# A change to a kernel

A Trainium2 kernel in raw Bass for eight cores. Each change is traced through the code before it is run; then its result is given, and at the end why.

## The inputs

From the reference program:

~~~python
D_MODEL = 1024
BATCH = 8
SEQ = 2048
DEPTH = 2
DEC_BATCH = 128
DEC_SEQ = 8
PAST_LEN = 16384
PAGE_SIZE = 128
N_MIXERS = 2
POOL_WINDOWS = (2, 4, 8, 16)
N_POOL_GROUPS = len(POOL_WINDOWS)
POOL_GROUP = D_MODEL // N_POOL_GROUPS
POOL_BUF = max(POOL_WINDOWS) - 1
CHUNK = 128
D_SGU = D_MODEL
N_SGU_GROUPS = 4
SGU_GROUP = D_SGU // N_SGU_GROUPS
D_FF = 4 * D_MODEL
EPS = 1e-6
N_POOL_LAYERS = (DEPTH + 1) // 2
N_SGU_LAYERS = DEPTH // 2
kernel_name = "pool_sgu_hybrid_decode_step"
def setup_inputs(seed: int = 0) -> dict:
    key = jax.random.key(seed)
    ks = jax.random.split(key, 24)
    f32 = jnp.float32
    nrm = lambda k, s, scale: jax.random.normal(k, s, f32) * scale
    return {
        "x_prompt": nrm(ks[0], (BATCH, SEQ, D_MODEL), 1.0),
        "x_sample": nrm(ks[1], (DEC_BATCH, DEC_SEQ, D_MODEL), 1.0),
        "c_prompt": nrm(ks[2], (BATCH, D_MODEL), 1.0),
        "c_sample": nrm(ks[3], (DEC_BATCH, D_MODEL), 1.0),
        "state_pool": nrm(ks[4], (N_POOL_LAYERS, DEC_BATCH, POOL_BUF, D_MODEL), 1.0),
        "norm_g": 1.0 + nrm(ks[5], (DEPTH, 2, D_MODEL), 0.05),
        "w_ada": nrm(ks[6], (DEPTH, D_MODEL, 6 * D_MODEL), 0.5 * D_MODEL ** -0.5),
        "b_ada": nrm(ks[7], (DEPTH, 6 * D_MODEL), 0.01),
        "w_pool": nrm(ks[8], (N_POOL_LAYERS, N_POOL_GROUPS, POOL_GROUP, POOL_GROUP), POOL_GROUP ** -0.5),
        "pool_scale": 1.0 + nrm(ks[9], (N_POOL_LAYERS, D_MODEL), 0.05),
        "sgu_w_in": nrm(ks[10], (N_SGU_LAYERS, D_MODEL, 2 * D_SGU), D_MODEL ** -0.5),
        "sgu_b_in": nrm(ks[11], (N_SGU_LAYERS, 2 * D_SGU), 0.01),
        "sgu_ln_g": 1.0 + nrm(ks[12], (N_SGU_LAYERS, D_SGU), 0.05),
        "sgu_ln_b": nrm(ks[13], (N_SGU_LAYERS, D_SGU), 0.01),
        "sgu_w_sp": nrm(ks[14], (N_SGU_LAYERS, N_SGU_GROUPS, CHUNK, CHUNK), CHUNK ** -0.5),
        "sgu_b_sp": 1.0 + nrm(ks[15], (N_SGU_LAYERS, N_SGU_GROUPS, CHUNK), 0.05),
        "sgu_w_out": nrm(ks[16], (N_SGU_LAYERS, D_SGU, D_MODEL), D_SGU ** -0.5),
        "mlp_w1": nrm(ks[17], (DEPTH, D_MODEL, D_FF), D_MODEL ** -0.5),
        "mlp_w2": nrm(ks[18], (DEPTH, D_FF, D_MODEL), D_FF ** -0.5),
        "final_g": 1.0 + nrm(ks[19], (D_MODEL,), 0.05),
    }
~~~

## The kernel

This version passes the check below. Parts that the changes do not touch are left out, as marked.

~~~python
import numpy as np
import concourse.bass as bass
import concourse.mybir as mybir
from concourse.bass_utils import run_bass_kernel_spmd
F32 = mybir.dt.float32
BF16 = mybir.dt.bfloat16
ALU = mybir.AluOpType
AF = mybir.ActivationFunctionType
D = 1024
NDC = 8
TP = 2048
TS = 128
T = TP + TS
NSEQ = 17
DFF = 4096
EPS = 1e-6
GR = [(0, 384), (384, 512), (896, 512), (1408, 384), (1792, 384)]
HW = T + 16 * len(GR)
SC = 2128
NRING = 6
NSQ = 9
GS = 5
RING = [(("ada", 0, 2), 0), (("ada", 0, 3), 1), (("wpool", 0, 0), 2), (("ada", 0, 4), 3), (("ada", 0, 5), 4),
# ... lines 24 to 34 left out
PIECES = [k for (k, s) in RING]
SLOT = dict(RING)
def pack_pieces(w_ada, w_pool, w_in, w_out, w1, w2):
    out = np.zeros((len(PIECES), 128, 4096), np.float32)
    src = {"ada": lambda l, a: w_ada[l][:, a * 512:(a + 1) * 512], "w1": lambda l, a: w1[l][:, a * 512:(a + 1) * 512],
           "w2": lambda l, a: w2[l][a * 512:(a + 1) * 512, :], "inu": lambda l, a: w_in[:, a * 512:(a + 1) * 512],
           "inv": lambda l, a: w_in[:, D + a * 512:D + (a + 1) * 512], "out": lambda l, a: w_out[:, a * 512:(a + 1) * 512],
           "wpool": lambda l, a: w_pool.reshape(1024, 256)}
    for i, (w, l, a) in enumerate(PIECES):
        blk = src[w](l, a)
        k = blk.shape[0] // 128
        m = blk.reshape(k, 128, blk.shape[1]).transpose(1, 0, 2).reshape(128, -1)
        out[i, :, 0:m.shape[1]] = m
    return out
class Signal:
    def __init__(self, nc, name, book, step=1):
        self.h = nc.alloc_semaphore(name)
        self.name = name
        self.book = book
        self.step = step
        self.n = 0
    def up(self, *key):
        self.n += self.step
        self.book[(self.name,) + key] = self.n
        return self.h
    def at(self, *key):
        if self.book["counted"]:
            return self.book[(self.name,) + key]
        return self.book.get((self.name,) + key, 1)
def last_reader(key):
    w, l, a = key
    if w == "ada":
        return ("ada", l, a)
    if w in ("w1", "w2"):
        g = GS if (l, a) == (0, 0) else 4
        return ("up", l, a, g, 3) if w == "w1" else ("dn", l, a, g, 7)
    if w == "inv":
        return ("gv", 4, 2, a)
    return ({"inu": "gu", "out": "ot"}[w], 4, a * 4 + 3)
def weave(na, nb):
    j = 0
    for i in range(na):
        yield 0, i
        while j < nb and (j + 1) * na <= (i + 1) * nb:
            yield 1, j
            j += 1
def steps(l):
    return [(b, g) for b in range(8) for g in ((4, 1, 2, 0, 3) if l == 1 and b == 7 else range(5))]
ASLOT = {}
# ... lines 84 to 88 left out
def build(book):
    nc = bass.Bass("TRN2", target_bir_lowering=False)
    def din(name, shape):
        return nc.dram_tensor(name, list(shape), F32, kind="ExternalInput")
    def dout(name, shape):
        return nc.dram_tensor(name, list(shape), F32, kind="ExternalOutput")
# ... lines 95 to 112 left out
    def sb(name, shape, dt):
        return nc.alloc_sbuf_tensor(name, list(shape), dt)
# ... lines 115 to 133 left out
    ps = [nc.alloc_psum_tensor("ps%d" % i, [128, 512], F32).ap() for i in range(8)]
    arb = arf.bitcast(BF16)
    sqf = sqt.bitcast(F32)
    def arF(lo, n):
        return arf[:, lo // 4:lo // 4 + n]
    def arB(lo, n):
        return arb[:, lo // 2:lo // 2 + n]
    def bcast(ap, *dims):
        return bass.AP(ap.tensor, ap.offset, [list(ap.ap[0])] + [list(d) for d in dims])
    V0, BIAS, WSPO, BINV, STMP = 16384, 24576, 28672, 30720, 32768
    bias = arF(BIAS, 1024).rearrange("p (c t) -> p c t", t=128)
    wsp = arB(WSPO, 1024).rearrange("p (g k t) -> p g k t", g=4, k=2)
    binv = arB(BINV, 1024)
    PSZ = 528 * 4 * 2
    WW, HH, H3, DS = V0, V0 + 4096, V0 + 9984, V0 + 14080
    GX = 6144
    VN, VPS, VBU, VFG, VBA, VLG, VLB, VCT, VRV, VCW = 0, 32, 40, 48, 56, 152, 160, 168, 304, 368
    def vcol(c, n=1):
        return vecs[:, c:c + n]
    def mod_bc(l, v, dc0, ndc):
        base = modT[:, l, v, dc0, 1:2]
        if ndc == 1:
            return bcast(base, [1, 16], [0, 8])
        return bcast(base, [NSEQ, ndc], [1, 16], [0, 8])
    def mcol(l, v, dc):
        return modT[:, l, v, dc, 0:1]
    def hb(g):
        return GR[g][0] + 16 * (g + 1)
    def pv(key, b):
        return ring[SLOT[key]].rearrange("p (a b) -> p a b", b=b)
    def pool_w(kind, k):
        return ring[3].rearrange("p (q a b) -> p q a b", q=2, b=256)[:, kind, k, :]
    def poolsum(g):
        o2 = V0 + (g % 2) * 2 * PSZ
        o4 = o2 + PSZ
        return arB(o2, 4 * 528).rearrange("p (c t) -> p c t", t=528), arB(o4, 4 * 528).rearrange("p (c t) -> p c t", t=528)
    def ubuf(g):
        n = GR[g][1]
        return arB(8192 * (g % 2), 8 * n).rearrange("p (f t) -> p f t", t=n)
    def hidden(l, b, g):
        n = GR[min(g, 4)][1]
        return arB(4096 * ASLOT[l, b, g], 4 * n).rearrange("p (f t) -> p f t", t=n)
    def up_cols(l, b, g):
        if (l, b) == (0, 0) and g >= 4:
            return (hb(4), 256, 0) if g == 4 else (SC, 128, 256)
        return hb(g), GR[g][1], 0
    def cols(tag):
        if tag == "ms":
            return TP, 128
        if tag == "f3":
            return GR[3][0], 256
        if tag == "fr":
            return GR[3][0] + 256, 128
        if tag == "m4":
            return GR[4][0], 256
        return GR[int(tag[1])]
    SUMMED = ("g0", "g1", "g2", "g3", "n0", "g4", "n1", "n2", "f4", "f1")
    INBANK = SUMMED + ("f2", "f0", "f3", "fr")
    SHARED = {"f2": (6, 7), "f0": (4, 5, 6, 7)}
    RBUF = {"p0": 0, "p1": 1, "m0": 0, "p2": 1, "m1": 0, "m2": 1, "p3": 0, "p4": 1, "m3": 0, "m4": 1, "ms": 0,
            "n3": 1, "n4": 0, "f2": 1, "f0": 0}
    ACCUM = {t: i % 4 for i, t in enumerate(SUMMED)}
    NORMBANK = 7
    def sig(name):
        return Signal(nc, name, book)
    def dma(name):
        return Signal(nc, name, book, 16)
# ... lines 201 to 206 left out
    tail_out, last_out, new_out, y_out = dma("tail_out"), dma("last_out"), dma("new_out"), dma("y_out")
    v_out = {"P": dma("vP_out"), "S": dma("vS_out")}
    acc = sig("acc")
    silu_d = sig("silu_done")
# ... lines 211 to 236 left out
    vn_d = sig("v_normed")
    mixb_d = sig("mix_biased")
    uv_d = sig("uv_done")
    vo_d = sig("v_scaled")
# ... lines 241 to 244 left out
    def tensor(pe):
        held = [None] * 8
        turn, nturn = [0], [7]
        def bank(b, freed, *key):
            if held[b] is not None:
                was, k = held[b]
                pe.wait_ge(was.h, was.at(*k))
            held[b] = (freed, key)
            return ps[b]
        def next_bank(name, freed, *key):
            b = turn[0]
            turn[0] = (b + 1) % nturn[0]
            book[("bank",) + name] = b
            return bank(b, freed, *key)
        def need_piece(key):
            s = ring_in[SLOT[key]]
            pe.wait_ge(s.h, s.at(key))
        def stat(tag):
            t0, n = cols(tag)
            last = z_d if tag in INBANK else ln_d
            if tag in ("f1", "f0"):
                book[("bank", "st", tag)] = 6
                p = bank(6, y_d, tag, 3 if tag == "f0" else 7)
            elif tag in ("f3", "fr"):
                p = next_bank(("st", tag), y_d, tag, 7)
            elif tag[0] == "f":
                p = bank(NORMBANK, y_d, tag, max(d for d in range(8) if d not in SHARED.get(tag, ())))
            elif tag in INBANK:
                p = bank(NORMBANK, smod_d, "root") if tag == "g4" else bank(NORMBANK, z_d, tag, 3)
            else:
                p = bank(NORMBANK, last, tag)
            if tag in SUMMED:
                pe.wait_ge(add_d.h, add_d.at(tag, 7))
                pe.matmul(p[:, 0:n], ones, sqt[:, 4096:4096 + n], start=True, stop=True).then_inc(acc.up("st", tag), 1)
                return
            if tag == "p0":
                pe.wait_ge(const_d.h, const_d.at("ones"))
            for dc in range(NDC):
                pe.wait_ge(sq_d.h, sq_d.at(tag, dc))
                si = book.get(("sq", tag, dc), 0)
                ins = pe.matmul(p[:, 0:n], ones, sqt[:, si * 512:si * 512 + n], start=(dc == 0), stop=(dc == 7))
            ins.then_inc(acc.up("st", tag), 1)
        def ada(l, a):
            key = ("ada", l, a)
            p = next_bank(key, mod_d, l, a, "sum")
            need_piece(key)
            if (l, a) == (0, 2):
                pe.wait_ge(silu_d.h, silu_d.at("c"))
            for jj in range(4):
                for dc in range(NDC):
                    ins = pe.matmul(p[:, jj * 32:jj * 32 + NSEQ], pv(key, 512)[:, dc, jj * 128:(jj + 1) * 128], siluT[:, dc, :],
                                    start=(dc == 0), stop=(dc == 7))
            ins.then_inc(acc.up(*key), 1)
        def busy(k):
            b = turn[0]
            turn[0] = (b + 1) % 7
            if held[b] is not None:
                was, kk = held[b]
                pe.wait_ge(was.h, was.at(*kk))
            held[b] = None
            for _ in range(k):
                pe.matmul(ps[b], ones, bcast(ones, [0, 4], [1, 128]), start=True, stop=True)
# ... lines 307 to 345 left out
        def up(l, b, g, fc):
            key = ("w1", l, b)
            c0, n, a0 = up_cols(l, b, g)
            p = next_bank(("up", l, b, g, fc), relu_d, l, b, g, fc)
            if fc == 0:
                need_piece(key)
                if b == 0 and g == GS:
                    pe.wait_ge(smod_d.h, smod_d.at(0, 1, 2))
                elif b == 0 and l == 1 and g == 4:
                    pe.wait_ge(smod_d.h, smod_d.at(1, 1, 2))
            for dc in range(NDC):
                if b == 0 and fc == 0 and g < GS:
                    if l == 0 and dc % 2:
                        pe.wait_ge(affv_d.h, affv_d.at("m%d" % g, dc))
                    else:
                        pe.wait_ge(affa_d.h, affa_d.at("mn"[l] + "%d" % g, dc))
                ins = pe.matmul(p[:, 0:n], pv(key, 512)[:, dc, fc * 128:(fc + 1) * 128], hT[:, dc, c0:c0 + n],
                                start=(dc == 0), stop=(dc == 7))
            ins.then_inc(acc.up("up", l, b, g, fc), 1)
# ... lines 365 to 397 left out
        def tab():
            p = next_bank(("tab",), tab_d, "bias", 7)
            for gi in range(4):
                pe.wait_ge(tab_d.h, tab_d.at("wsp", gi))
                ins = pe.matmul(p[:, gi * 128:(gi + 1) * 128], ones, wsp[:, gi, 0, :], start=True, stop=True)
            ins.then_inc(acc.up("tab"), 1)
# ... lines 404 to 417 left out
        def gv(g, tt, hf):
            key = ("inv", 1, hf)
            c0 = hb(g) + tt * 128
            p = next_bank(("gv", g, tt, hf), v_d, g, tt, hf)
            if g == 0 and tt == 0:
                need_piece(key)
                s = binv_in
                pe.wait_ge(s.h, s.at("b"))
                pe.wait_ge(const_d.h, const_d.at("first"))
            for dc in range(NDC):
                pe.matmul(p, hT[:, dc, c0:c0 + 128], pv(key, 512)[:, dc, :], start=(dc == 0), stop=False)
            pe.matmul(p, first, binv[:, hf * 512:(hf + 1) * 512], start=False, stop=True).then_inc(acc.up("gv", g, tt, hf), 1)
        def mx(g, cc):
            t0, n = GR[g]
            p = next_bank(("mx", g, cc), uv_d, g, cc)
            for tt in range(n // 128):
                if cc == 0:
                    pe.wait_ge(vn_d.h, vn_d.at(g, tt))
                kk = 1 if t0 + tt * 128 >= TP else 0
                c0 = hb(g) + tt * 128
                ins = pe.matmul(p[:, tt * 128:(tt + 1) * 128], hT[:, cc, c0:c0 + 128], wsp[:, cc // 2, kk, :], start=True, stop=True)
            ins.then_inc(acc.up("mx", g, cc), 1)
        def ot(g, dco):
            key = ("out", 1, dco // 4)
            n = GR[g][1]
            name = ("ot", g, dco)
            p = next_bank(name, st_d if g == 4 else x_d, *name)
            if dco % 4 == 0:
                need_piece(key)
            for cc in range(NDC):
                if dco == 0:
                    pe.wait_ge(uv_d.h, uv_d.at(g, cc))
                ins = pe.matmul(p[:, 0:n], pv(key, 512)[:, cc, (dco % 4) * 128:(dco % 4 + 1) * 128], ubuf(g)[:, cc, :],
                                start=(cc == 0), stop=(cc == 7))
            ins.then_inc(acc.up(*name), 1)
        def two(f, a, g, *js):
            for j in js:
                f(0, a, g, j)
# ... lines 456 to 535 left out
        up(0, 1, 1, 0)
        stat("ms")
        up(0, 1, 1, 1)
        for d in range(4):
# ... lines 540 to 543 left out
        dn(0, 1, 0, 4)
        dn(0, 1, 0, 5)
        up(0, 1, 1, 3)
        for d in range(0, 4, 2):
            dn(0, 0, GS, d)
            dn(0, 0, GS, d + 1)
            dn(0, 1, 0, 6 + d // 2)
        ada(1, 0)
        for d in range(4, 8):
            dn(0, 0, GS, d)
        for b, g in steps(0)[7:]:
            pb, pg = (b, g - 1) if g else (b - 1, 4)
            for kind, i in weave(4, 8):
                if kind == 0:
                    up(0, b, g, i)
                    if b == 7 and (g, i) in ((2, 3), (3, 3)):
                        stat("g%d" % (g - 2))
                else:
                    dn(0, pb, pg, i)
            if 1 <= b <= 6 and g in (1, 3) and (b, g) != (1, 1):
                ada(1, 2 * (b - 1) + (g == 3))
            if (b, g) == (6, 4):
                tab()
        for kind, i in weave(8, 8):
            if kind == 0:
                gu(0, i)
            else:
                dn(0, 7, 4, i)
        for tt in range(3):
            gv(0, tt, 0)
            gv(0, tt, 1)
            if tt == 1:
                stat("g2")
        for g in range(1, 5):
            nt = GR[g][1] // 128
            for kind, i in weave(7 + nt, 8):
                if kind == 1:
                    mx(g - 1, i)
                elif i < 8:
                    gu(g, i)
                    if g > 1 and i == 7:
                        stat("n%d" % (g - 2))
                else:
                    gv(g, i - 8, 0)
                    gv(g, i - 8, 1)
            gv(g, nt - 1, 0)
            gv(g, nt - 1, 1)
            for d in range(8):
                ot(g - 1, d)
                if g < 3 and d == 3:
                    stat("g%d" % (g + 2))
        for kind, i in weave(8, 4):
            if kind == 0:
                mx(4, i)
            else:
                up(1, 0, 0, i)
        stat("n3")
        for kind, i in weave(4, 8):
            if kind == 0:
                up(1, 0, 1, i)
            else:
                ot(4, i)
        for g in (2, 3):
            for kind, i in weave(4, 8):
                if kind == 0:
                    up(1, 0, g, i)
                    if (g, i) == (2, 2):
                        stat("n4")
                else:
                    dn(1, 0, g - 2, i)
        for kind, i in weave(4, 16):
            if kind == 0:
                up(1, 0, 4, i)
            else:
                dn(1, 0, 2 + i // 8, i % 8)
        prev = (0, 4)
        for b, g in steps(1)[5:-1]:
            if (b, g) == (7, 4):
                turn[0], nturn[0] = turn[0] % 6, 6
            for kind, i in weave(4, 8):
                if kind == 0:
                    up(1, b, g, i)
                    if b == 7 and (g, i) in ((2, 2), (0, 1)):
                        stat({2: "f4", 0: "f1"}[g])
                else:
                    dn(1, prev[0], prev[1], i)
            prev = (b, g)
        up(1, 7, 3, 0)
        for d in range(8):
            dn(1, 7, 0, d)
            if d == 2:
                stat("f2")
        for fc in range(1, 4):
            up(1, 7, 3, fc)
        stat("f0")
        for d in range(8):
            dn(1, 7, 3, d, 0)
        for d in range(6):
            dn(1, 7, 3, d, 1)
# ... lines 643 to 646 left out
    TILES = [(g, tt) for g in range(5) for tt in range(GR[g][1] // 128)]
    VTURN = TILES[:14] + ["smod"] + TILES[14:]
    def vslot(who):
        return V0 + 4096 * (VTURN.index(who) % 2)
    def scalar(act):
        slots = [None] * NSQ
        turn = [0]
        def claim(lo, hi, freed, *key):
            done = []
            for i in range(lo, hi):
                if slots[i] is not None and slots[i] not in done:
                    was, k = slots[i]
                    act.wait_ge(was.h, was.at(*k))
                    done.append(slots[i])
                slots[i] = (freed, key)
        def sq(tag, *dcs):
            t0, n = cols(tag)
            kind, g = tag[0], tag[1]
            for dc in dcs:
                if kind == "p":
                    if dc == 0:
                        s = x_in[int(g)]
                        act.wait_ge(s.h, s.at("x"))
                elif tag == "ms":
                    act.wait_ge(x_d.h, x_d.at("sp", dc // 4))
                elif kind == "m":
# ... lines 673 to 696 left out
        def root(tag):
# ... lines 698 to 703 left out
            if tag in RBUF:
                ri = RBUF[tag]
                if rheld[ri] is not None:
                    was, k = rheld[ri]
                    act.wait_ge(was.h, was.at(*k))
                rheld[ri] = {"ms": (smod_d, (0, 1, 0)), "n4": (smod_d, (1, 1, 0))}.get(tag, (z_d, (tag, 3)))
                if tag not in SHARED:
                    o = rstd[ri][:, 0:n]
# ... lines 712 to 715 left out
            act.activation(out=o, in_=o, func=AF.Exp, scale=-0.5).then_inc(root_d.up(tag), 1)
        def aff(tag, *dcs):
            g = int(tag[1])
            n = 256 if g == 4 else GR[g][1]
            l = int(tag[0] == "n")
            for dc in dcs:
                hs = hT[:, dc, hb(g):hb(g) + n]
                act.wait_ge(z_d.h, z_d.at(tag, dc // 2))
                if g == 0 and dc % 4 == 0:
                    act.wait_ge(mod_d.h, mod_d.at(l, 8 + dc // 4, "gain"))
                    act.wait_ge(mod_d.h, mod_d.at(l, 6 + dc // 4, "sum"))
                act.activation(out=hs, in_=hs, func=AF.Identity, bias=mcol(l, 3, dc), scale=mcol(l, 4, dc)).then_inc(affa_d.up(tag, dc), 1)
# ... lines 728 to 742 left out
        def hid(l, b, g, fc):
            _, n, a0 = up_cols(l, b, g)
            av = hidden(l, b, g)[:, fc, a0:a0 + n]
            act.wait_ge(relu_d.h, relu_d.at(l, b, g, fc))
            act.activation(out=av, in_=av, func=AF.Square).then_inc(hid_d.up(l, b, g, fc), 1)
        def both(l, b, g, *fcs):
            for fc in fcs:
                relu(l, b, g, fc)
                hid(l, b, g, fc)
        def gelu_u(g, fc):
            n = GR[g][1]
            act.wait_ge(acc.h, acc.at("gu", g, fc))
            if fc == 0:
                act.wait_ge(acc.h, acc.at(*(("dn", 0, 7, 2 + 2 * g, 7) if g < 2 else ("ot", g - 2, 7))))
            act.activation(out=ubuf(g)[:, fc, :], in_=ps[book.get(("bank", "gu", g, fc), 0)][:, 0:n], func=AF.Gelu, bias=vcol(VBU + fc),
                           scale=1.0).then_inc(u_d.up(g, fc), 1)
        def gelu_v(g, tt):
            i = VTURN.index((g, tt))
            for hf in range(2):
                act.wait_ge(acc.h, acc.at("gv", g, tt, hf))
                if hf == 0:
                    if i < 2:
                        act.wait_ge(tab_d.h, tab_d.at("wsp", 3))
                    elif VTURN[i - 2] == "smod":
                        act.wait_ge(smod_d.h, smod_d.at(1, 0, 2))
                    else:
                        act.wait_ge(vn_d.h, vn_d.at(*VTURN[i - 2]))
                act.activation(out=arF(vslot((g, tt)) + hf * 2048, 512), in_=ps[book.get(("bank", "gv", g, tt, hf), 0)],
                               func=AF.Gelu).then_inc(v_d.up(g, tt, hf), 1)
        def gain(tag, dc):
            t0, n = cols(tag)
            xs = xT[:, dc, t0:t0 + n]
            act.wait_ge(sq_d.h, sq_d.at(tag, dc))
            act.activation(out=xs, in_=xs, func=AF.Identity, scale=vcol(VFG + dc)).then_inc(gain_d.up(tag, dc), 1)
# ... lines 777 to 800 left out
        sq("m2", 0)
        aff("m0", 0, 2)
        aff("m1", 0, 2)
        sq("m2", 1, 2)
        aff("m0", 4, 6)
        aff("m1", 4, 6)
        sq("m2", 3, 4, 5, 6, 7)
        both(0, 0, 0, 0, 1)
# ... lines 809 to 813 left out
        for i in range(4):
            sq("p3", 2 + i)
            aff("m2", 2 * i)
        sq("p3", 6, 7)
        relu(0, 0, 0, 3)
# ... lines 819 to 840 left out
        sq("m4", 0)
        aff("m3", 0, 2, 4, 6)
        sq("m4", *range(1, 8))
        root("m4")
        both(0, 0, 2, 2)
        aff("m4", 0, 2, 4, 6)
        both(0, 0, 2, 3)
        both(0, 0, 3, *range(4))
        both(0, 0, 4, *range(4))
        both(0, 1, 0, 0, 1, 2)
        act.wait_ge(hist_d.h, hist_d.at("d", 3))
        sq("ms", *range(8))
        both(0, 1, 0, 3)
        relu(0, 1, 1, 0)
        root("ms")
        hid(0, 1, 1, 0)
        both(0, 1, 1, 1, 2)
# ... lines 858 to 875 left out
        for g in range(1, 5):
            for fc in range(8):
# ... lines 878 to 880 left out
                if g > 2:
                    aff("n%d" % (g - 3), fc)
                if g < 3 and fc > 1:
                    sq("g%d" % (g + 2), *((0, 1), (2, 3), (4,), (5,), (6,), (7,))[fc - 2])
# ... lines 885 to 888 left out
            if g == 4:
                aff("n2", *range(8))
            for dc in range(8 if g == 4 else 6):
                sq("n%d" % (g - 1), dc)
# ... lines 893 to 896 left out
        for fc in range(4):
            aff("n3", 2 * fc, 2 * fc + 1)
            both(1, 0, 1, fc)
            sq("n4", 2 * fc, 2 * fc + 1)
        both(1, 0, 2, 0, 1, 2)
        root("n4")
        both(1, 0, 2, 3)
        for fc in range(4):
            both(1, 0, 3, fc)
            aff("n4", 2 * fc, 2 * fc + 1)
        both(1, 0, 4, *range(4))
        for b, g in steps(1)[5:-1]:
# ... lines 909 to 939 left out
    def vector(dve):
        pend = [None]
        def z(tag, *ds):
            t0, n = cols(tag)
            if int(tag[1]) == 4:
                n = 256
            R = ps[NORMBANK] if tag in INBANK else rstd[RBUF[tag]]
            c0 = hb(int(tag[1]))
            for d in ds:
                if d == 0:
                    dve.wait_ge(root_d.h, root_d.at(tag))
                dve.tensor_tensor(out=hT[:, 2 * d:2 * d + 2, c0:c0 + n], in0=xT[:, 2 * d:2 * d + 2, t0:t0 + n],
                                  in1=bcast(R[:, 0:n], [0, 2], [1, n]), op=ALU.mult).then_inc(z_d.up(tag, d), 1)
        def halo(g):
            n = GR[g][1]
            a, b = hb(g) + n - 16, hb(g + 1) - 16
            dve.wait_ge(z_d.h, z_d.at("p%d" % g, 3))
            dve.tensor_copy(out=hT[:, :, b:b + 16], in_=hT[:, :, a:a + 16]).then_inc(z_d.up("halo", g), 1)
        def aff(tag, *dcs):
            g = int(tag[1])
            n = 256 if g == 4 else GR[g][1]
            l, vA, vS = (0, 4, 3) if tag[0] == "m" else (1, 1, 0)
            for dc in dcs:
                hs = hT[:, dc, hb(g):hb(g) + n]
                dve.wait_ge(z_d.h, z_d.at(tag, dc // 2))
                if g == 0 and dc % 4 < 2:
                    dve.wait_ge(mod_d.h, mod_d.at(l, 2 * vA + dc // 4, "gain"))
                    dve.wait_ge(mod_d.h, mod_d.at(l, 2 * vS + dc // 4, "sum"))
                dve.tensor_scalar(out=hs, in0=hs, scalar1=mcol(l, vA, dc), scalar2=mcol(l, vS, dc), op0=ALU.mult,
                                  op1=ALU.add).then_inc(affv_d.up(tag, dc), 1)
# ... lines 970 to 1003 left out
        def ada_all(l, a):
            ada(l, a, "sum")
            if a // 2 in (1, 4) or (l, a // 2) == (0, 2):
                ada(l, a, "gain")
        def xpm(g, *dcos):
            t0, n = GR[g][0], (GR[g][1] if g < 4 else 256)
            for dco in dcos:
                xs = xT[:, dco, t0:t0 + n]
                p = ps[book.get(("bank", "pm", g, dco), 0)]
                dve.wait_ge(acc.h, acc.at("pm", g, dco))
                if g == 0 and dco % 4 == 0:
                    dve.wait_ge(mod_d.h, mod_d.at(0, 4 + dco // 4, "gain"))
                dve.scalar_tensor_tensor(out=xs, in0=p[:, 0:n], scalar=mcol(0, 2, dco), in1=xs, op0=ALU.mult,
                                         op1=ALU.add).then_inc(x_d.up("pm", g, dco), 1)
        stmp = [0]
        added = [None, None]
        def flush():
            if pend[0] is not None:
                done, name, dco, so = pend[0]
                pend[0] = None
                xs = xT[:, dco, TP:T]
                dve.wait_ge(st_d.h, st_d.at(*done))
                dve.tensor_tensor(out=xs, in0=xs, in1=arF(so, 128), op=ALU.add).then_inc(x_d.up(*name), 1)
        def resid(kind, l, vG, dco, g, *rest, part=None):
            name = (kind,) + rest + (g, dco) + (() if part is None else (part,))
            p = ps[book.get(("bank",) + name, 0)]
            t0, n = GR[min(g, 4)]
            s0 = 0
            if g == GS:
                n = 0
            elif g == 4:
                n = 256
                s0 = 256
                if (kind, rest) == ("dn", (0, 0)):
                    s0 = None
            else:
                s0 = None
            if part is not None:
                t0, n = ((t0, 256), (t0 + 256, 128))[part]
            dve.wait_ge(acc.h, acc.at(*name))
            if (kind, rest, g) in (("dn", (0, 0), 0), ("ot", (), 0), ("dn", (1, 0), 0)) and dco % 4 == 0:
                dve.wait_ge(mod_d.h, mod_d.at(l, 2 * vG + dco // 4, "sum"))
            if n:
                xs = xT[:, dco, t0:t0 + n]
                dve.scalar_tensor_tensor(out=xs, in0=p[:, 0:n], scalar=mcol(l, vG, dco), in1=xs, op0=ALU.mult,
                                         op1=ALU.add).then_inc(x_d.up(*name), 1)
            if s0 is not None:
                i = stmp[0]
                stmp[0] = 1 - i
                so = STMP + 512 * i
                if added[i] is not None:
                    dve.wait_ge(x_d.h, x_d.at(*added[i]))
                added[i] = (kind + "s",) + name[1:]
                dve.tensor_tensor(out=arF(so, 128).rearrange("p (b t) -> p b t", t=8), in0=p[:, s0:s0 + 128].rearrange("p (b t) -> p b t", t=8),
                                  in1=mod_bc(l, vG, dco, 1), op=ALU.mult).then_inc(st_d.up(*name), 1)
            flush()
            if s0 is not None:
                pend[0] = (name, (kind + "s",) + name[1:], dco, so)
        def xdn(l, b, g, *dcos, part=None):
            for dco in dcos:
                resid("dn", l, 5, dco, g, l, b, part=part)
            if g >= 4 and dcos[-1] == 7:
                flush()
        def smod(l, k, i):
            tag, off = {(0, 1): ("ms", V0), (1, 0): ("g4", vslot("smod")), (1, 1): ("n4", vslot(TILES[15]))}[l, k]
            vA, vS = (1, 0) if k == 0 else (4, 3)
            tmp = arF(off, 1024).rearrange("p (c t) -> p c t", t=128)
            t4 = arF(off, 1024).rearrange("p (c b t) -> p c b t", c=8, t=8)
            if i == 0:
                R = R1s if tag == "g4" else (rstd[RBUF[tag]][:, 0:128] if tag == "ms" else rstd[RBUF[tag]][:, 256:384])
                dve.wait_ge(root_d.h, root_d.at(tag))
                if tag == "g4":
                    dve.wait_ge(smod_d.h, smod_d.at("root"))
                    dve.wait_ge(vn_d.h, vn_d.at(*TILES[12]))
                if tag == "n4":
                    dve.wait_ge(v_out["P"].h, v_out["P"].at("v"))
                dve.tensor_tensor(out=tmp, in0=xT[:, :, TP:T], in1=bcast(R, [0, 8], [1, 128]), op=ALU.mult).then_inc(smod_d.up(l, k, 0), 1)
            elif i == 1:
                dve.wait_ge(smod_d.h, smod_d.at(l, k, 0))
                dve.tensor_tensor(out=t4, in0=t4, in1=mod_bc(l, vA, 0, 8), op=ALU.mult).then_inc(smod_d.up(l, k, 1), 1)
            else:
                dve.wait_ge(smod_d.h, smod_d.at(l, k, 1))
                dve.tensor_tensor(out=hT[:, :, SC:SC + 128].rearrange("p c (b t) -> p c b t", t=8), in0=t4, in1=mod_bc(l, vS, 0, 8),
                                  op=ALU.add).then_inc(smod_d.up(l, k, 2), 1)
        dSf = arB(DS, 1024).rearrange("p (c t) -> p c t", t=8)
        Hf = arB(HH, 8 * 16 * 23).rearrange("p (c j) -> p c j", j=23)
        H4 = arB(HH, 8 * 16 * 23).rearrange("p (c b j) -> p c b j", c=8, j=23)
        h32 = arF(H3, 1024).rearrange("p (c t) -> p c t", t=128)
        h4 = arF(H3, 1024).rearrange("p (c b t) -> p c b t", c=8, t=8)
        S2 = sqt[:, 0:96 * 23].rearrange("p (c j) -> p c j", j=23)
        S4 = sqt[:, 2560:2560 + 64 * 23].rearrange("p (c j) -> p c j", j=23)
        def hist(i):
            if i == "x":
                dve.wait_ge(rootc_d.h, rootc_d.at("p4"))
                dve.wait_ge(acc.h, acc.at("pm", 3, 7))
                dve.tensor_tensor(out=h32, in0=xT[:, :, TP:T], in1=bcast(R1s, [0, 8], [1, 128]), op=ALU.mult).then_inc(hist_d.up("x"), 1)
            elif i == "a":
                dve.wait_ge(hist_d.h, hist_d.at("x"))
                dve.tensor_tensor(out=h4, in0=h4, in1=mod_bc(0, 1, 0, 8), op=ALU.mult).then_inc(hist_d.up("a"), 1)
            elif i == "s":
                dve.wait_ge(hist_d.h, hist_d.at("a"))
                dve.wait_ge(mod_d.h, mod_d.at(0, 1, "sum"))
                dve.tensor_tensor(out=h4, in0=h4, in1=mod_bc(0, 0, 0, 8), op=ALU.add).then_inc(hist_d.up("s"), 1)
            elif i == "c":
                dve.wait_ge(hist_in.h, hist_in.at("h"))
                dve.wait_ge(hist_d.h, hist_d.at("s"))
                dve.tensor_copy(out=H4[:, :, :, 15:23], in_=h4).then_inc(hist_d.up("c"), 1)
            elif i == 2:
                dve.wait_ge(hist_d.h, hist_d.at("c"))
                dve.wait_ge(acc.h, acc.at("st", "m4"))
                dve.tensor_tensor(out=S2[:, :, 1:23], in0=Hf[:, 32:128, 1:23], in1=Hf[:, 32:128, 0:22], op=ALU.add).then_inc(hist_d.up(2), 1)
                dve.tensor_tensor(out=dSf[:, 0:32, :], in0=Hf[:, 0:32, 15:23], in1=Hf[:, 0:32, 14:22], op=ALU.add).then_inc(hist_d.up("w2"), 1)
            elif i == 4:
                dve.wait_ge(hist_d.h, hist_d.at(2))
                dve.tensor_tensor(out=S4[:, :, 3:23], in0=S2[:, 32:96, 3:23], in1=S2[:, 32:96, 1:21], op=ALU.add).then_inc(hist_d.up(4), 1)
                dve.tensor_tensor(out=dSf[:, 32:64, :], in0=S2[:, 0:32, 15:23], in1=S2[:, 0:32, 13:21], op=ALU.add).then_inc(hist_d.up("w4"), 1)
            elif i == 8:
                dve.wait_ge(hist_d.h, hist_d.at(4))
                dve.tensor_tensor(out=dSf[:, 64:96, :], in0=S4[:, 0:32, 15:23], in1=S4[:, 0:32, 11:19], op=ALU.add).then_inc(hist_d.up("w8"), 1)
                dve.tensor_tensor(out=S2[:, 64:96, 7:23], in0=S4[:, 32:64, 7:23], in1=S4[:, 32:64, 3:19], op=ALU.add).then_inc(hist_d.up(8), 1)
            else:
                dve.wait_ge(hist_d.h, hist_d.at(8))
                dve.tensor_tensor(out=dSf[:, 96:128, :], in0=S2[:, 64:96, 15:23], in1=S2[:, 64:96, 7:15], op=ALU.add).then_inc(hist_d.up("w16"), 1)
        def histd(gi):
            dve.wait_ge(hist_d.h, hist_d.at("w%d" % (2 << gi)))
            dve.scalar_tensor_tensor(out=dSf[:, gi * 32:(gi + 1) * 32, :], in0=dSf[:, gi * 32:(gi + 1) * 32, :], scalar=1.0 / (2 << gi),
                                     in1=Hf[:, gi * 32:(gi + 1) * 32, 15:23], op0=ALU.mult, op1=ALU.subtract).then_inc(hist_d.up("d", gi), 1)
# ... lines 1131 to 1143 left out
        def vtile(g, tt):
            k = TILES.index((g, tt))
            L = lnst[k % 2]
            off = vslot((g, tt))
            for hf in range(2):
                dve.wait_ge(v_d.h, v_d.at(g, tt, hf))
                if hf == 0 and k >= 2:
                    dve.wait_ge(vn_d.h, vn_d.at(*TILES[k - 2]))
                dve.bn_stats(out=L[:, hf * 6:hf * 6 + 6], in_=arF(off + hf * 2048, 512)).then_inc(lnst_d.up(g, tt, hf), 1)
            dve.wait_ge(lnst_d.h, lnst_d.at(g, tt, 1))
            dve.bn_aggr(out=L[:, 12:14], in_=L[:, 0:12]).then_inc(lnst_d.up(g, tt, "a"), 1)
            dve.wait_ge(lnst_d.h, lnst_d.at(g, tt, "a"))
            dve.tensor_scalar(out=L[:, 14:15], in0=L[:, 13:14], scalar1=float(EPS), scalar2=None, op0=ALU.add).then_inc(lnst_d.up(g, tt, "e"), 1)
        def vnorm(g, tt):
            k = TILES.index((g, tt))
            L = lnst[k % 2]
            vf = arF(vslot((g, tt)), 1024)
            c0 = hb(g) + tt * 128
            dve.wait_ge(lnr_d.h, lnr_d.at(g, tt))
            dve.wait_ge(acc.h, acc.at("gv", g, tt, 1))
            dve.tensor_scalar(out=hT[:, :, c0:c0 + 128], in0=vf.rearrange("p (c t) -> p c t", t=128), scalar1=L[:, 12:13], scalar2=L[:, 15:16],
                              op0=ALU.subtract, op1=ALU.mult).then_inc(vn_d.up(g, tt), 1)
            if k >= 15:
                dve.wait_ge(vn_d.h, vn_d.at(g, tt))
                dve.tensor_scalar(out=vf, in0=vf, scalar1=L[:, 12:13], scalar2=L[:, 15:16], op0=ALU.subtract,
                                  op1=ALU.mult).then_inc(vo_d.up("f", k - 15), 1)
        def mixb(g, cc):
            npr = GR[g][1] if g < 4 else 256
            p = ps[book.get(("bank", "mx", g, cc), 0)]
            dve.wait_ge(acc.h, acc.at("mx", g, cc))
            if (g, cc) == (0, 0):
                dve.wait_ge(tab_d.h, tab_d.at("bias", 7))
            ins = dve.scalar_tensor_tensor(out=p[:, 0:npr].rearrange("p (a b) -> p a b", b=128), in0=p[:, 0:npr].rearrange("p (a b) -> p a b", b=128),
                                           scalar=vcol(VLG + cc), in1=bcast(bias[:, cc, :], [0, npr // 128], [1, 128]), op0=ALU.mult, op1=ALU.add)
            if g == 4:
                ins = dve.scalar_tensor_tensor(out=p[:, 256:384].rearrange("p (a b) -> p a b", b=8), in0=p[:, 256:384].rearrange("p (a b) -> p a b", b=8),
                                               scalar=vcol(VLG + cc), in1=bcast(bias[:, cc, :], [0, 16], [1, 8]), op0=ALU.mult, op1=ALU.add)
            ins.then_inc(mixb_d.up(g, cc), 1)
        def mixu(g, cc):
            n = GR[g][1]
            uv = ubuf(g)[:, cc, :]
            dve.wait_ge(u_d.h, u_d.at(g, cc))
            dve.wait_ge(mixb_d.h, mixb_d.at(g, cc))
            dve.tensor_tensor(out=uv, in0=ps[book.get(("bank", "mx", g, cc), 0)][:, 0:n], in1=uv, op=ALU.mult).then_inc(uv_d.up(g, cc), 1)
        def xot(g, *dcos):
            for dco in dcos:
                resid("ot", 1, 2, dco, g)
            if g == 4 and dcos[-1] == 7:
                flush()
        def y(tag, *dcs):
            t0, n = cols(tag)
            for dc in dcs:
                xs = xT[:, dc, t0:t0 + n]
                dve.wait_ge(root_d.h, root_d.at(tag))
                dve.scalar_tensor_tensor(out=xs, in0=xs, scalar=vcol(VFG + dc), in1=ps[book.get(("bank", "st", tag), NORMBANK)][:, 0:n], op0=ALU.mult,
                                         op1=ALU.mult).then_inc(y_d.up(tag, dc), 1)
        def vout(hf, k, what):
            vh = arF(vslot(TILES[15 + k]) + hf * 2048, 512)
            if what == "mul":
                dve.wait_ge(gain_in.h, gain_in.at(hf))
                dve.wait_ge(vo_d.h, vo_d.at("f", k))
                dve.tensor_tensor(out=vh, in0=vh, in1=arF(GX, 512), op=ALU.mult).then_inc(vo_d.up("mul", hf, k), 1)
            else:
                dve.wait_ge(shift_in.h, shift_in.at(hf))
                dve.wait_ge(vo_d.h, vo_d.at("mul", hf, k))
                dve.tensor_tensor(out=vh, in0=vh, in1=arF(BINV, 512), op=ALU.add).then_inc(vo_d.up("add", hf, k), 1)
# ... lines 1210 to 1275 left out
        psum(2, 8)
        aff("m0", 1, 3)
        xpm(2, 1)
        z("m1", 1)
# ... lines 1280 to 1282 left out
        z("m1", 3)
        aff("m1", 1, 3)
        ada_all(0, 7)
        aff("m0", 5, 7)
        aff("m1", 5, 7)
        xpm(2, 4, 5, 6, 7)
        z("m2", 0, 1, 2, 3)
        aff("m2", 1, 3, 5, 7)
        z("p3", 0, 1)
        ada_all(0, 10)
# ... lines 1293 to 1315 left out
        xpm(4, 1, 2)
        aff("m3", 1, 3, 5, 7)
        xpm(4, *range(3, 8))
        xdn(0, 0, 1, 0, 1, 2, 3)
        hist("x")
        z("m4", 0, 1, 2, 3)
        aff("m4", 1, 3, 5, 7)
        xdn(0, 0, 1, 4, 5, 6, 7)
        hist("a")
# ... lines 1325 to 1347 left out
        spx()
        smod(0, 1, 0)
        smod(0, 1, 1)
        smod(0, 1, 2)
        xdn(0, 1, 0, *range(6))
        for d in range(0, 4, 2):
# ... lines 1354 to 1357 left out
        for b, g in steps(0)[7:]:
            pb, pg = (b, g - 1) if g else (b - 1, 4)
            for d in range(8):
                xdn(0, pb, pg, d)
                if b == 7 and g == 3:
                    if d < 4:
                        z("g0", d)
                    else:
                        aff("g0", 2 * d - 8, 2 * d - 7)
                if b == 7 and g == 4 and d:
                    if d < 5:
                        z("g1", d - 1)
                    else:
                        aff("g1", *((0, 1), (2, 3, 4), (5, 6, 7))[d - 5])
            if 1 <= b <= 6 and g in (1, 3) and (b, g) != (1, 1):
                ada_all(1, 2 * (b - 1) + (g == 3))
            if (b, g) == (5, 4):
                w32 = arF(V0, 1024).rearrange("p (g k t) -> p g k t", g=4, k=2)
                m32 = arF(V0 + 4096, 256).rearrange("p (k t) -> p k t", k=2)
                dve.wait_ge(wsp_in.h, wsp_in.at("w"))
                dve.wait_ge(msk_in.h, msk_in.at("m"))
                dve.wait_ge(new_out.h, new_out.at("h"))
                for gi in range(4):
                    dve.tensor_tensor(out=wsp[:, gi, :, :], in0=w32[:, gi, :, :], in1=m32, op=ALU.mult).then_inc(tab_d.up("wsp", gi), 1)
            if (b, g) == (6, 4):
                p = ps[book.get(("bank", "tab"), 0)]
                dve.wait_ge(acc.h, acc.at("tab"))
                dve.wait_ge(bsp_in.h, bsp_in.at("b"))
                for cc in range(8):
                    dve.scalar_tensor_tensor(out=bias[:, cc, :], in0=p[:, (cc // 2) * 128:(cc // 2 + 1) * 128], scalar=vcol(VLB + cc), in1=bias[:, cc, :],
                                             op0=ALU.mult, op1=ALU.add).then_inc(tab_d.up("bias", cc), 1)
        xdn(0, 7, 4, *range(8))
        vtile(0, 0)
        vtile(0, 1)
        vnorm(0, 0)
        vtile(0, 2)
        vnorm(0, 1)
        vnorm(0, 2)
        z("g2", 0, 1, 2, 3)
        for g in range(1, 5):
            nt = GR[g][1] // 128
            for kind, i in weave(7 + nt, 8):
                if kind == 1:
                    mixb(g - 1, i)
                    if i:
                        mixu(g - 1, i - 1)
                    if g in (2, 3) and i < 4:
                        z("g%d" % (g + 1), i)
                        if (g, i) == (3, 3):
                            dve.tensor_copy(out=R1s, in_=ps[NORMBANK][:, 256:384]).then_inc(smod_d.up("root"), 1)
                elif i >= 8:
                    vtile(g, i - 8)
                    if i > 8:
                        vnorm(g, i - 9)
            mixu(g - 1, 7)
            vtile(g, nt - 1)
            vnorm(g, nt - 2)
            if g > 1:
                z("n%d" % (g - 2), 0, 1, 2, 3)
            vnorm(g, nt - 1)
            if g == 3:
                for i in range(3):
                    smod(1, 0, i)
            for d in range(8):
                xot(g - 1, d)
                if g < 4 and d < 4:
                    aff("g%d" % (g + 1), 2 * d, 2 * d + 1)
        for cc in range(8):
            mixb(4, cc)
            if cc:
                mixu(4, cc - 1)
        mixu(4, 7)
        z("n3", 0, 1, 2, 3)
        for d in range(8):
            xot(4, d)
            if d == 1:
                for k in range(2):
                    vout(0, k, "mul")
                for k in range(2):
                    vout(0, k, "add")
        xdn(1, 0, 0, 0, 1, 2, 3)
        for k in range(2):
            vout(1, k, "mul")
        for k in range(2):
            vout(1, k, "add")
        xdn(1, 0, 0, 4, 5, 6, 7)
        xdn(1, 0, 1, 0, 1, 2)
        z("n4", 0, 1, 2, 3)
        xdn(1, 0, 1, 3)
        smod(1, 1, 0)
        xdn(1, 0, 1, 4)
        smod(1, 1, 1)
        xdn(1, 0, 1, 5)
        smod(1, 1, 2)
        xdn(1, 0, 1, 6, 7)
        for g in (2, 3):
            xdn(1, 0, g, *range(8))
        prev = (0, 4)
        for b, g in steps(1)[5:-1]:
            for d in range(8):
                xdn(1, prev[0], prev[1], d)
                if b == 7 and g == 2:
                    if d == 3:
                        y("f4", 0, 1)
                    if d == 5:
                        y("f4", 2, 3, 4)
                    if d == 7:
                        y("f4", 5, 6, 7)
                if b == 7 and g == 0:
                    if d == 3:
                        y("f1", 0, 1)
                    if d in (4, 5, 6, 7):
                        y("f1", d - 2)
            prev = (b, g)
        y("f1", 6)
        xdn(1, 7, 0, 0, 1)
        y("f1", 7)
        xdn(1, 7, 0, 2, 3, 4)
        y("f2", 0)
        xdn(1, 7, 0, 5, 6, 7)
        y("f2", 1, 2, 3, 4, 5)
        xdn(1, 7, 3, 0, 1, 2, part=0)
        y("f0", 0)
        xdn(1, 7, 3, 3, 4, 5, 6, 7, part=0)
        xdn(1, 7, 3, *range(8), part=1)
        y("f0", 1, 2, 3)
        y("f3", *range(8))
        y("fr", *range(8))
    def gpsimd(pool):
        slot_of = {}
        def load_x(g):
            t0, n = GR[g]
            pool.dma_start(out=xT[:, :, t0:t0 + n], in_=d_xp.ap()[:, 8 * t0:8 * t0 + 8 * n].rearrange("p (c t) -> p c t", t=n)).then_inc(x_in[g].up("x"), 16)
        def load(*keys):
            for key in keys:
                s = SLOT[key]
                if s in slot_of:
                    was = slot_of[s]
                    if key == ("w2", 0, 1):
                        pool.wait_ge(acc.h, acc.at("pm", 4, 7))
                    elif was[0] == "wpool":
                        pool.wait_ge(poolw_d.h, poolw_d.at(7, 1))
                    else:
                        pool.wait_ge(acc.h, acc.at(*last_reader(was)))
# ... lines 1502 to 1508 left out
        def add(tag, *dcs):
# ... lines 1510 to 1512 left out
            for dc in dcs:
# ... lines 1514 to 1518 left out
                if dc == 7:
# ... lines 1520 to 1523 left out
                    if tag == "f4":
                        pool.wait_ge(acc.h, acc.at("st", "n4"))
                pool.tensor_tensor(out=o, in0=fa, in1=sqf[:, 512 * si:512 * si + n], op=ALU.add).then_inc(add_d.up(tag, dc), 1)
        def lnr(g, tt):
            L = lnst[TILES.index((g, tt)) % 2]
            pool.wait_ge(lnst_d.h, lnst_d.at(g, tt, "e"))
            pool.tensor_tensor(out=L[:, 15:16], in0=L[:, 14:15], in1=mhalf, op=ALU.pow).then_inc(lnr_d.up(g, tt), 1)
        def yp(tag, dc):
            t0, n = cols(tag)
            xs = xT[:, dc, t0:t0 + n]
            pool.wait_ge(gain_d.h, gain_d.at(tag, dc))
            pool.wait_ge(rootc_d.h, rootc_d.at(tag))
            pool.tensor_tensor(out=xs, in0=xs, in1=rstd[RBUF[tag]][:, 0:n], op=ALU.mult).then_inc(yp_d.up(tag, dc), 1)
# ... lines 1537 to 1576 left out
    def sync(sp):
# ... lines 1578 to 1585 left out
        sp.wait_ge(new_out.h, new_out.at("h"))
        sp.dma_start(out=arF(V0, 1024).rearrange("p (g k t) -> p g k t", g=4, k=2), in_=d_wsp.ap()).then_inc(wsp_in.up("w"), 16)
        sp.dma_start(out=arF(V0 + 4096, 256).rearrange("p (k t) -> p k t", k=2), in_=d_msk.ap()).then_inc(msk_in.up("m"), 16)
        sp.dma_start(out=arF(BIAS, 1024), in_=bass.AP(d_bsp, 0, [[0, 128], [1, 1024]])).then_inc(bsp_in.up("b"), 16)
        sp.wait_ge(acc.h, acc.at("ot", 2, 7))
        sp.wait_ge(acc.h, acc.at("gv", 4, 2, 1))
# ... lines 1592 to 1597 left out
        for k, (o, who) in enumerate(((o_vP, "P"), (o_vS, "S"))):
            sp.dma_start(out=o.ap(), in_=arF(vslot(TILES[15 + k]), 1024)).then_inc(v_out[who].up("v"), 16)
        for tag in ("f4", "f1", "f2", "f0", "f3", "fr"):
            t0, n = cols(tag)
# ... lines 1602 to 1610 left out
        sp.wait_ge(last_out.h, last_out.at("l"))
        sp.wait_ge(v_out["P"].h, v_out["P"].at("v"))
        sp.wait_ge(v_out["S"].h, v_out["S"].at("v"))
        sp.wait_ge(y_out.h, y_out.at("fr", 6))
    with nc.Block() as block:
# ... lines 1616 to 1621 left out
def build_program():
    book = {"counted": False}
    build(book)
    book["counted"] = True
    return build(book)
_CACHE = {}
def kernel(x_prompt, x_sample, c_prompt, c_sample, state_pool, norm_g, w_ada, b_ada, w_pool, pool_scale,
# ... lines 1629 to 1649 left out
    for gi in range(4):
        wsp_pack[:, gi, 0, :] = sgu_w_sp[0, gi].T
        wsp_pack[:, gi, 1, :] = np.tile(sgu_w_sp[0, gi][:8, :8].T, (16, 16))
        bsp_pack[0, gi * 256:(gi + 1) * 256] = np.tile(sgu_b_sp[0, gi], 2)
# ... lines 1654 to 1679 left out
    R = res.results
# ... lines 1681 to 1696 left out
~~~

## The check

Each version is built for the chip and then run in the instruction-level simulator with its race detector on. The run must end, and the outputs must be finite and agree with the reference within bounds. A version can fail by a data race, a semaphore race, a deadlock, NaN or inf, wrong values, a read of memory that it has not written, or a refusal by the build. The simulator fills memory that was never written with NaN and refuses most reads of bytes that still belong to an earlier tile.

## Change 1, to the kernel above

~~~diff
--- before.py
+++ after.py
@@ -1065,7 +1065,7 @@
             if g >= 4 and dcos[-1] == 7:
                 flush()
         def smod(l, k, i):
-            tag, off = {(0, 1): ("ms", V0), (1, 0): ("g4", vslot("smod")), (1, 1): ("n4", vslot(TILES[15]))}[l, k]
+            tag, off = {(0, 1): ("ms", V0), (1, 0): ("g4", vslot("smod")), (1, 1): ("n4", BIAS)}[l, k]
             vA, vS = (1, 0) if k == 0 else (4, 3)
             tmp = arF(off, 1024).rearrange("p (c t) -> p c t", t=128)
             t4 = arF(off, 1024).rearrange("p (c b t) -> p c b t", c=8, t=8)
@@ -1076,7 +1076,7 @@
                     dve.wait_ge(smod_d.h, smod_d.at("root"))
                     dve.wait_ge(vn_d.h, vn_d.at(*TILES[12]))
                 if tag == "n4":
-                    dve.wait_ge(v_out["P"].h, v_out["P"].at("v"))
+                    dve.wait_ge(mixb_d.h, mixb_d.at(4, 7))
                 dve.tensor_tensor(out=tmp, in0=xT[:, :, TP:T], in1=bcast(R, [0, 8], [1, 128]), op=ALU.mult).then_inc(smod_d.up(l, k, 0), 1)
             elif i == 1:
                 dve.wait_ge(smod_d.h, smod_d.at(l, k, 0))
@@ -1412,8 +1412,6 @@
             mixu(g - 1, 7)
             vtile(g, nt - 1)
             vnorm(g, nt - 2)
-            if g > 1:
-                z("n%d" % (g - 2), 0, 1, 2, 3)
             vnorm(g, nt - 1)
             if g == 3:
                 for i in range(3):
@@ -1422,6 +1420,8 @@
                 xot(g - 1, d)
                 if g < 4 and d < 4:
                     aff("g%d" % (g + 1), 2 * d, 2 * d + 1)
+                if g > 1 and d > 3:
+                    z("n%d" % (g - 2), d - 4)
         for cc in range(8):
             mixb(4, cc)
             if cc:
@@ -1435,21 +1435,19 @@
                     vout(0, k, "mul")
                 for k in range(2):
                     vout(0, k, "add")
-        xdn(1, 0, 0, 0, 1, 2, 3)
+        xdn(1, 0, 0, 0, 1, 2, 3, 4, 5)
+        z("n4", 0, 1, 2, 3)
+        smod(1, 1, 0)
+        xdn(1, 0, 0, 6)
+        smod(1, 1, 1)
+        xdn(1, 0, 0, 7)
+        smod(1, 1, 2)
+        xdn(1, 0, 1, 0, 1, 2, 3)
         for k in range(2):
             vout(1, k, "mul")
         for k in range(2):
             vout(1, k, "add")
-        xdn(1, 0, 0, 4, 5, 6, 7)
-        xdn(1, 0, 1, 0, 1, 2)
-        z("n4", 0, 1, 2, 3)
-        xdn(1, 0, 1, 3)
-        smod(1, 1, 0)
-        xdn(1, 0, 1, 4)
-        smod(1, 1, 1)
-        xdn(1, 0, 1, 5)
-        smod(1, 1, 2)
-        xdn(1, 0, 1, 6, 7)
+        xdn(1, 0, 1, 4, 5, 6, 7)
         for g in (2, 3):
             xdn(1, 0, g, *range(8))
         prev = (0, 4)
~~~

### Trace

1. The diff, hunk by hunk.
 - `smod` table: the scratch of `smod(1, 1, ·)` moves from `vslot(TILES[15])` to `BIAS` in the arena, 1024 fp32 per partition.
 - `smod`, `i == 0`: the wait on `v_out["P"]` becomes a wait on `mixb_d` at `(4, 7)`.
 - Group loop: `z("n%d" % (g - 2), 0, 1, 2, 3)` is removed from between the last two `vnorm` calls. It touches PSUM bank 7, `hT` and `z_d`.
 - Same loop, over `d`: one call `z("n%d" % (g - 2), d - 4)` is added for each `d > 3`, after `xot(g - 1, d)`.
 - Layer-1 start: `z("n4")` and the three `smod(1, 1, ·)` calls move earlier, into `xdn(1, 0, 0, ·)`, and `vout(1, ·)` moves later.

2. New scratch address. `BIAS` is 24576 and `arF(BIAS, 1024)` covers 4096 bytes, 24576 to 28672. `WSPO` begins at 28672, so the spatial weights are untouched. The `bias` view has the same 4096 bytes. The `V` slots end at 16384 + 8192 = 24576. No neighbour is cut by the extent.

3. Is `bias` still being read when `smod(1, 1, 0)` writes it? Its printed readers are the `scalar_tensor_tensor` calls in `mixb`, plus the table building in step `(6, 4)`, which is far earlier. The last is `mixb(4, 7)`, whose second instruction carries `ins.then_inc(mixb_d.up(g, cc), 1)`. The new wait is for exactly that value, on the same in-order Vector queue. The slot table `ASLOT` lies in left-out lines 84 to 88, so a hidden tile at 24576 cannot be excluded or asserted. This stays open and carries no weight.

4. Does dropping the `v_out["P"]` wait expose the old slot? `smod(1, 1, ·)` no longer touches `vslot(TILES[15])`. The output DMA reads that slot and `vout` writes it, and neither depends on the dropped wait for its own order in the printed lines. Closed as far as they show.

5. Normalisation calls `n0`, `n1`, `n2`. In `z`, `R = ps[NORMBANK] if tag in INBANK else rstd[RBUF[tag]]`. `SUMMED` contains `"n0"`, `"n1"`, `"n2"`, and `INBANK` includes `SUMMED`, so each of these calls reads bank 7. For these tags the bank is released only by `z_d` at `(tag, 3)`, since the `INBANK` line in `stat` ends with `bank(NORMBANK, z_d, tag, 3)`. The question is who waits for that release and where.

6. TensorE users of bank 7 in the group loop. `next_bank` rotates with `nturn[0]` = 7, so it takes banks 0 to 6 only, and bank 7 belongs to `stat`. By trip of the loop over `g`:
 - `g` = 1: no `stat("n…")`, because `g > 1` is false. After `ot(0, 3)` comes `stat("g3")`.
 - `g` = 2: after `gu(2, 7)` comes `stat("n0")`. After `ot(1, 3)` comes `stat("g4")`, since `g < 3 and d == 3`.
 - `g` = 3: after `gu(3, 7)` comes `stat("n1")`, and no `stat` sits inside `ot(2, ·)`.
 - `g` = 4: after `gu(4, 7)` comes `stat("n2")`, again with none inside `ot(3, ·)`.

7. Trip `g` = 2 on TensorE. `stat("n0")` leaves `held[7] = (z_d, ("n0", 3))`. Then `ot(1, 0)`, `ot(1, 1)`, `ot(1, 2)` and `ot(1, 3)` are issued, followed by `stat("g4")`. For that tag the line is `p = bank(NORMBANK, smod_d, "root") if tag == "g4" else ...`. The `smod_d` pair is only the new holder's release. Inside `bank`, `was, k = held[b]` yields `z_d` and `("n0", 3)`, and `pe.wait_ge(was.h, was.at(*k))` runs first. TensorE therefore halts here until `z("n0", 3)` has completed. `ot(1, 4)` to `ot(1, 7)` follow this wait in the stream.

8. Trip `g` = 2 on VectorE after the change. The loop over `d` runs:
 - `d` = 0 to 3: `xot(1, d)`, then `aff("g3", 2 * d, 2 * d + 1)`; the guard `d > 3` is false.
 - `d` = 4: `xot(1, 4)`, then `z("n0", 0)`.
 - `d` = 5: `xot(1, 5)`, then `z("n0", 1)`.
 - `d` = 6: `xot(1, 6)`, then `z("n0", 2)`.
 - `d` = 7: `xot(1, 7)`, then `z("n0", 3)`.
 `xot(1, 4)` calls `resid("ot", 1, 2, 4, 1)`, which executes `dve.wait_ge(acc.h, acc.at(*name))` with `name = ("ot", 1, 4)`. That increment comes from the last matmul of `ot(1, 4)`.

9. Does this close a cycle? VectorE stands at `xot(1, 4)` waiting for `ot(1, 4)`. TensorE has not issued `ot(1, 4)`, because it stands in `stat("g4")` waiting for `z("n0", 3)`. That call is behind `xot(1, 4)` on VectorE. Each engine waits on something behind the other's wait.

10. Could the counters satisfy either wait another way? `Signal.up` adds 1 per registered increment, and in the second build `at` returns the recorded count. `z_d` is raised by VectorE from `z` and `halo`, in queue order. The four `n0` increments now follow `xot(1, 4)`, so the recorded count for `("n0", 3)` is not reached before it. `acc` rises with TensorE's finished groups in its own order, and the Trainium skill (TensorE) states that matmuls start and complete in program order. The recorded count for `("ot", 1, 4)` follows `stat("g4")`, whose own `acc` increment is also pending. Neither can be met by a different increment.

11. Does an unseen line reset `held[7]` between `stat("n0")` and `stat("g4")`? The calls there are `mx`, `gu`, `gv` and `ot`. `mx`, `gv` and `ot` are printed and go through `next_bank`; only the body of `gu` is left out. Its reader `gelu_u` takes the bank from `book` under `"gu"`, the entry that `next_bank` writes, and bank 7 is outside that rotation. The removed line had placed all four `z("n0")` calls before any `xot(1, ·)`, so the wait in `stat("g4")` could be met. The moved line loses exactly that order.

12. Remaining trips. For `g` = 3, the next bank-7 user after `n1` is `stat("n2")` in trip 4, by which time `ot(2, 7)` is issued, so no cycle arises. For `g` = 4, `stat("n3")` waits for `("n2", 3)` after all of `ot(3, ·)`, which also closes. Only `g` = 2 has a `stat` inside its `ot` loop with an `n` tag still held.

13. Layer-1 reorder, briefly. `z("n4")` now follows `xdn(1, 0, 0, 5)`, which needs `dn(1, 0, 0, 5)`. TensorE has `stat("n4")` after `up(1, 0, 2, 2)` in the first weave. With 4 ups and 8 downs that precedes `dn(1, 0, 0, 4)`, so the statistic is issued earlier than the awaited product. No cycle shows there.

14. Weighing. The `BIAS` scratch has its wait, with only the `ASLOT` lines unknown. The cycle between `stat("g4")` and `xot(1, 4)` is fixed by program order on both engines and holds on every schedule, before any layer-1 code that the other hunks alter. The forecast is a hang in trip `g` = 2, with TensorE and VectorE waiting on each other.

Verdict before the run: it deadlocks (chance of passing: 2 in 100).

### Result

The version deadlocked.

~~~text
DeadlockException: Deadlock detected!
simulate(): machine quiescent with 5 timeline(s) still parked — deadlock:
  Core 0: DVE waits for PE, PE waits for DVE.
  Core 0: DVE is stuck at I-13791 (EventSemaphore, just before kernel.py:1048): acc (Sem126) is 649 and must be >= 651. PE I-5566 (Matmult, kernel.py:278) would add 1, but comes 2 instructions after I-5564, where PE is stuck; 578 more instructions would add to it.
  Core 0: PE is stuck at I-5564 (EventSemaphore, just before kernel.py:278): z_done (Sem142) is 60 and must be >= 64. DVE I-13794 (TensorTensor, kernel.py:951) would add 1, but comes 3 instructions after I-13791, where DVE is stuck; 23 more instructions would add to it.
  Core 0: PL is stuck at I-15423 (EventSemaphore, just before kernel.py:1524): square_done (Sem128) is 140 and must be >= 141. ACT I-11052 (Activation, kernel.py:695) would add 1, but comes 2 instructions after I-11050, where ACT is stuck; 75 more instructions would add to it.
  Core 0: SP is stuck at I-15576 (EventSemaphore, just before kernel.py:1593): acc (Sem126) is 649 and must be >= 685. PE I-5566 (Matmult, kernel.py:278) would add 1, but comes 2 instructions after I-5564, where PE is stuck; 578 more instructions would add to it.
  Core 0: ACT is stuck at I-11050 (EventSemaphore, just before kernel.py:695): x_done (Sem147) is 438 and must be >= 439. DVE I-13792 (TensorScalarPtr, kernel.py:1048) would add 1, but comes 1 instruction after I-13791, where DVE is stuck; 427 more instructions would add to it.
~~~

## Trying a fix

Step 9 found it. DVE, with `acc` at 649, needs 651 from `ot(1, 4)`. `stat("g4")` supplies 650, but PE waits before it for `z_done` 64, `z("n0", 3)`, against 60. All four `z` calls must precede `xot(1, 4)`; interleaving them at `d` 0 to 3 supplies that.

~~~diff
--- before.py
+++ after.py
@@ -1421,6 +1421,6 @@
                 if g < 4 and d < 4:
                     aff("g%d" % (g + 1), 2 * d, 2 * d + 1)
-                if g > 1 and d > 3:
-                    z("n%d" % (g - 2), d - 4)
+                if g > 1 and d < 4:
+                    z("n%d" % (g - 2), d)
         for cc in range(8):
             mixb(4, cc)
~~~

`z("n0", 3)` now needs only `ot(1, 3)`, which TensorE issues before `stat("g4")`, so the loop opens. The `z_d` order is unchanged, and `n1` and `n2` wait on fewer residuals than in the failing version. The remaining risk is the hunk that the hang hid: a left-out `ASLOT` entry may place a layer-1 hidden tile on `BIAS`, at slot 6, while `smod(1, 1, 0)` writes there. Chance of passing: 72 in 100.

The patched version passed the check.

The run confirms that the cycle opens and that the `BIAS` scratch and early `z("n4")` pass with it; neither was tested alone, nor was the patched version run on a chip. The patch cures the fault. It gives up the later place of `z`, for `n1` and `n2` needlessly. "must precede" holds only while `stat("g4")` comes right after `ot(1, 3)`; moving `stat("g4")` behind `ot(1, 7)` would also open this cycle, which was not run. "needs only" omits `root_d`.

## Why change 1 failed

The deciding rule shows in the message: each engine's list runs in order, and a wait blocks what follows. Before the change all four `z("n0", ...)` calls ran ahead of any `xot(1, ...)`, so bank 7 was released without `ot(1, 4)`. The waits are program instructions, so a chip would hang too; the Trainium skill on debugging hangs names unsatisfiable semaphore waits as a cause.

The trace in hindsight. The forecast was right. Steps 7 to 9 decided it: the wait inherited from `n0` in `stat("g4")`, the loop run by hand for `d` = 4 to 7, and the closed cycle. Step 11 is false in a detail that does not alter the forecast: it lists `gu` among the calls between `stat("n0")` and `stat("g4")`. In fact `stat("n0")` follows `gu(2, 7)`, the last `gu` of that trip, so only `mx`, `gv` and `ot` lie between, all of them printed. Its conclusion holds without the left-out body of `gu`. Step 3 left the `ASLOT` lines open; the patched version keeps the `BIAS` scratch and passes, so the simulator found no conflict there. Step 13's early `z("n4")` also stays in the patched version, so it closes no cycle there.

To carry over. When a call that frees a PSUM bank is moved behind waits for later matmuls, find the next `bank` call for that bank on TensorE and check that every product awaited before the release is issued ahead of that call.
